# A change to a kernel

A Trainium2 kernel in raw Bass. Each change is traced through the code before it is run; then its result is given, and at the end why.

## The inputs

From the reference program:

~~~python
D_MODEL = 1024
BATCH = 1
SEQ = 512
DEPTH = 1
DEC_BATCH = 8
DEC_SEQ = 4
PAST_LEN = 1024
PAGE_SIZE = 128
GLA_HEADS = 4
GLA_DK = 64
GLA_DV = 128
GLA_GATE_RANK = 16
GLA_TAU = 16.0
GLA_CHUNK = 16
GLA_WIDTH = GLA_HEADS * GLA_DV
NSA_HEADS = 8
NSA_KV_GROUPS = 2
NSA_REP = NSA_HEADS // NSA_KV_GROUPS
NSA_DH = 64
NSA_WIDTH = NSA_HEADS * NSA_DH
KV_WIDTH = NSA_KV_GROUPS * NSA_DH
CMP_STRIDE = 16
CMP_LEN = 2 * CMP_STRIDE
SEL_BLOCK = 64
SEL_PER = SEL_BLOCK // CMP_STRIDE
SEL_TOP_N = 16
WINDOW = 512
Q_BLOCK = 64
D_FF = 2816
CONV_W = 3
RMS_EPS = 1e-6
BIG = 1e30
IN_SIZES = (GLA_HEADS * GLA_DK, GLA_HEADS * GLA_DK, GLA_WIDTH, GLA_GATE_RANK, GLA_WIDTH,
            NSA_WIDTH, KV_WIDTH, KV_WIDTH, KV_WIDTH, KV_WIDTH, KV_WIDTH, KV_WIDTH, 3 * NSA_HEADS)
D_IN = sum(IN_SIZES)
kernel_name = "hymba_gla_nsa_convffn_step"
~~~

The reference program's inputs, by name, type and shape:

~~~text
x_prompt: float32 [1, 512, 1024]
x_sample: float32 [8, 4, 1024]
cache_kv: float32 [1, 80, 128, 4, 2, 64]
cache_win: float32 [1, 8, 512, 2, 2, 64]
state_gla: float32 [1, 8, 4, 64, 128]
state_conv: float32 [1, 8, 2, 2816]
page_table: int32 [8, 8]
c_prompt: float32 [1, 1024]
c_sample: float32 [8, 1024]
norm1: float32 [1, 1024]
norm2: float32 [1, 1024]
w_ada: float32 [1, 1024, 6144]
b_ada: float32 [1, 6144]
w_in: float32 [1, 1024, 2856]
w_gla_a: float32 [1, 16, 256]
b_gla_a: float32 [1, 256]
gla_norm: float32 [1, 512]
q_norm: float32 [1, 64]
kc_norm: float32 [1, 64]
ks_norm: float32 [1, 64]
kw_norm: float32 [1, 64]
w_ck: float32 [1, 32, 64, 64]
w_cv: float32 [1, 32, 64, 64]
nsa_norm: float32 [1, 512]
w_out: float32 [1, 1024, 1024]
w_up: float32 [1, 1024, 2816]
w_gate: float32 [1, 1024, 2816]
conv_w: float32 [1, 3, 2816]
conv_b: float32 [1, 2816]
w_down: float32 [1, 2816, 1024]
~~~

## The kernel

This version passes the check below. Parts that the changes do not touch are left out, as marked.

~~~python
import math
from contextlib import ExitStack
import numpy as np
import concourse.bass as bass
from concourse import mybir
F32 = mybir.dt.float32
I32 = mybir.dt.int32
F32R = mybir.dt.float32r
ALU = mybir.AluOpType
ACT = mybir.ActivationFunctionType
AX = mybir.AxisListType
P = 128
# ... lines 13 to 15 left out
NB = 8
TS = 4
NS = NB * TS
TURNS = 2
SPT = NB // TURNS
# ... lines 21 to 23 left out
QT = SEQ // P
TILES = QT + 1
ROWS = [P] * QT + [NS]
PAST = 1024
PAGES = PAST // P
H = 4
DK = 64
DV = 128
CH = 16
NCH = P // CH
G = 2
R = 4
DH = 64
CMP = 32
CST = 16
NCP = SEQ // CST - 1
NCS = PAST // CST - 1
# ... lines 41 to 46 left out
SEQS = 1 + NB
BAND = 32
# ... lines 49 to 54 left out
STREAM = ([("a", n) for n in range(4)]
          + [("w", C_GA, 528), ("w", 0, 512), ("w", C_GV, 512),
# ... lines 57 to 63 stand in the diff
        if item[0] == "a":
            continue
        c0, width = item[1], item[2]
# ... lines 67 to 78 left out
def constant_columns():
    at, cols = 0, {}
    for name, width in (("ident", P), ("eps", 1), ("fold", BAND), ("tri", P), ("tri16", P), ("stri", NS), ("stri16", NS),
                        ("seqmask", NB), ("dist", SEQ), ("cbias", QT * G * R * 32), ("cmask", QT * 32),
# ... lines 83 to 89 left out
STATES = EC + NB * 2 * DV
def constants():
# ... lines 92 to 101 left out
    e = CST * np.arange(32)[None, None] + CMP - 1
# ... lines 103 to 138 left out
        at = self.base + self.n
# ... lines 140 to 148 left out
def hybrid_layer(nc, A, out, cst):
    scr_gate = nc.dram_tensor("scr_gate", (SPT, G * R, TS, 3, TURNS), F32, kind="Internal").ap()
    with ExitStack() as ctx:
# ... lines 152 to 157 left out
        bank = [twin[n][:, h, :] for n, h in ((0, 0), (0, 1), (1, 0), (1, 1), (2, 0), (3, 0), (3, 1), (2, 1))]
# ... lines 159 to 169 left out
        with ExitStack() as scope:
            feat, ring, z, gr, qk, room, cs = [scope.enter_context(nc.sbuf_tensor(n, sh, F32)) for n, sh in shapes.items()]
# ... lines 172 to 186 left out
        gss = sb("gss", [P, TILES, H + 1])
        table = sb("table", [1, NB * PAGES], I32)
        x = room[:, 14000:14000 + TILES * D].rearrange("p (t d) -> p t d", d=D)
        def at(a, *shape, rows=P):
            n = 1
            for s in shape:
                n *= s
            v = room[0:rows, a:a + n]
            if len(shape) == 2:
                return v.rearrange("p (a b) -> p a b", b=shape[1])
            if len(shape) == 3:
                return v.rearrange("p (a b c) -> p a b c", b=shape[1], c=shape[2])
            return v
        def const(name, rows=P):
            return cs[0:rows, CC[name][0]:CC[name][1]]
# ... lines 202 to 208 left out
        ident, eps = const("ident"), const("eps")
        zf = z[:, :, :].rearrange("p a b -> p (a b)")
        rf = ring[:, :, :].rearrange("p a b -> p (a b)")
        cond, cexp = at(0, P, rows=SEQS * KD), at(1024, P, rows=SEQS * KD)
        frows = qk[0:20, :, :].rearrange("p a b -> p (a b)")[:, 0:DF]
        rows = at(9984, P, rows=74)
# ... lines 215 to 223 left out
        gaT = at(5504, TOK, rows=17)
# ... lines 225 to 231 left out
        ebl, efac, ebs = at(8288, 2, QT), at(8296, 2, QT), at(8304, 2, NB)
        knew = at(18576, TILES, 4)
        ob, attS = at(8320, DV), at(8448, H, NS, rows=NS)
        own = at(12832, 2, NB, NS)
# ... lines 236 to 244 stand in the diff
        pt = [[at(4096 + (2 * n + g) * PTW, PTW) for g in range(G)] for n in range(2)]
        cpt = at(10752, G, SEQ)
# ... lines 247 to 249 left out
        cmn, crs = at(13152, QT * G * R), at(13184, QT * G * R)
        smn, srs, sfac = at(13216, 8), at(13224, 8), at(13232, 8)
# ... lines 252 to 269 stand in the diff
        qbd = zf[:, 6956:7084].rearrange("p (s g r) -> p s g r", s=SPT, g=G)
        pc, pb, peq = zf[:, 7084:7147], zf[:, 7147:7161], zf[:, 7161:7175]
        sqs, ors = zf[:, 5696:5824].rearrange("p (r n) -> p r n", r=R), zf[:, 5824:5856]
        spare = CC["tri"][0]
# ... lines 274 to 280 stand in the diff
        hacc, hrs = zf[:, 2 * TOK:3 * TOK], zf[:, 3 * TOK:4 * TOK]
        stmp = [at(18352, NS), zf[:, 1088:1088 + NS]]
        ys = [at(18352 + n * P, P, rows=NS) for n in range(6)] + [zf[0:NS, 8672 + n * P:8672 + (n + 1) * P] for n in range(2)]
        act = at(0, FT, TOK)
        cv = zf[:, 0:2 * TOK].rearrange("p (a b) -> p a b", a=2)
        cin = zf[:, 1088:1088 + 2 * NB * 6].rearrange("p (a b) -> p a b", a=2)
# ... lines 287 to 307 left out
        def down_tile(s, k):
            c = k // KD
            low, high = down_part(s, c)
            w = slice((k - PARTS[c][0]) * P, (k - PARTS[c][0] + 1) * P)
# ... lines 312 to 317 left out
        ada_out, ada_row, ada_t, mod_ok = map(sem, ("ada_out", "ada_row", "ada_t", "mod_ok"))
# ... lines 319 to 326 left out
        dec_ok, keyc_ok, att_out, att_ok, o_out, o_ok = map(
            sem, ("dec_ok", "keyc_ok", "att_out", "att_ok", "o_out", "o_ok"))
        ld_s0, vm_ok, sg_out, sg_ok = map(sem, ("ld_s0", "vm_ok", "sg_out", "sg_ok"))
# ... lines 330 to 366 left out
        DONE = []
        done_a = done_u = 0
        for n, item in enumerate(STREAM):
            mine = [u for u in UNITS if u[1] == n]
            done_a, done_u = done_a + (item[0] == "a"), done_u + len(mine)
            DONE.append((ada_out, done_a) if not mine else (sr_out, 3) if item[1] == C_GA
                        else (unit_out, done_u - (mine[0][0] == "t")))
        ROWED = [STREAM.index(w) for w in (("w", 0, 512), ("w", C_GA, 528), ("w", C_GV, 512), ("w", C_NQ, 512), ("w", C_KC, 512),
# ... lines 375 to 393 left out
        def norm_bank(k):
            return bank[(0, 1, 2, 3, 7, 4, 5, 0)[k]]
# ... lines 396 to 402 stand in the diff
            return arow[(0 if m < 4 else 2 if m < 8 else 4) + m % 2]
        def stream_slot(n):
            p = PLACE[n]
# ... lines 406 to 411 left out
            return ring[:, p, :] if p < 2 else zf[:, (p - 2) * SLOT:(p - 1) * SLOT]
        def loaded(n):
            if PLACE[n] >= 4:
                return ld_frows, 64 if PLACE[n] == 4 else 128
            return ld_place[PLACE[n]], 16 * PLACE[:n + 1].count(PLACE[n])
        KC2_DONE = DONE[ROWED[5]]
# ... lines 418 to 425 left out
        def piece_home(p):
# ... lines 427 to 429 left out
            half = slice(w // 3 * 512, (w // 3 + 1) * 512)
            blocks = slice(w // 3 * 32, (w // 3 + 1) * 32)
            return dTs[:, s, half] if w % 3 == 2 else dTc[w % 3][:, :, s, blocks]
        def piece_source(p):
            b = bank[piece_bank(p)][:, :]
            return b if p % 7 == 6 or p % 7 % 3 == 2 else b.rearrange("p (m j) -> p j m", j=CST)
# ... lines 436 to 450 left out
        def _(sp):
# ... lines 452 to 454 left out
            for name, first, n in (("norm1", 0, 8), ("norm2", 8, 8), ("b_ada", 16, 48), ("gla_norm", 66, 4)):
                sp.dma_start(rows[first:first + n, :],
                             A[name].rearrange("l (k p) -> (l k) p", p=P)).then_inc(ld_rows, 16)
            for name, row in (("kc_norm", 64), ("q_norm", 65)):
                for g in range(G):
                    sp.dma_start(rows[row:row + 1, g * DH:(g + 1) * DH], A[name]).then_inc(ld_rows, 16)
            nsa_rows = A["nsa_norm"].rearrange("l (g r d) -> (l r) g d", g=G, r=R)
            for g in range(G):
                sp.dma_start(rows[70:74, g * DH:(g + 1) * DH], nsa_rows[:, g, :]).then_inc(ld_rows, 16)
            w_ada = A["w_ada"].rearrange("l (k p) n -> (l p) k n", p=P)
            w_in = A["w_in"].rearrange("l (k p) n -> (l p) k n", p=P)
            def load_block_weights():
                for kv, name, ld in ((1, "w_cv", ld_wv), (0, "w_ck", ld_wk)):
                    halves = A[name][0].rearrange("(h j) d e -> h d j e", h=2)
                    for g in range(G):
                        for h in range(2):
# ... lines 471 to 476 stand in the diff
                    sp.wait_ge(xn_ok, TILES)
                if item == ("a", 7):
# ... lines 479 to 487 stand in the diff
                    sp.dma_start(cs[:, EC:STATES], cst[:, EC:STATES]).then_inc(ld_consts, 16)
                    break
                c0, width = (item[1] * 512, 512) if item[0] == "a" else item[1:]
                sp.dma_start(stream_slot(n)[:, 0:KD * width].rearrange("p (k n) -> p k n", k=KD),
                             (w_ada if item[0] == "a" else w_in)[:, :, c0:c0 + width]).then_inc(loaded(n)[0], 16)
# ... lines 493 to 534 left out
            sp.wait_ge(ada_out, 10)
            sp.wait_ge(st_gla, 32)
            for b in range(NB):
                load_keys(b, numbers.pop(b))
                if b < 2 or 3 <= b < NB - 2:
# ... lines 540 to 545 left out
            for n in range(KD):
# ... lines 547 to 557 left out
                if n >= 4:
                    sp.wait_ge(y_out, 1)
                    m, part = 10 + (n - 4) // 2, slice(n % 2 * 4, n % 2 * 4 + 4)
                    sp.dma_start(stream_slot(STREAM.index(("a", m))).rearrange("p (k n) -> p k n", k=KD)[:, part, :],
                                 w_ada[:, part, m * 512:(m + 1) * 512]).then_inc(ld_frows, 16)
# ... lines 563 to 580 left out
            def store_result(n):
                sp.wait_ge(res_ok[n % 2], 2 * (n // 2) + 2)
                col = slice(n * P, (n + 1) * P)
# ... lines 584 to 597 left out
            sp.wait_ge(st_gate, 16 * NB)
# ... lines 599 to 603 left out
        def _(pool):
# ... lines 605 to 610 left out
            for i, n in enumerate(SPLIT):
                pool.wait_ge(sr_out, ROW_NTH[ROWED.index(n)])
                for k in range(KD):
                    pool.wait_ge(u_high_ok, KD // 2 * i + k // 2 + 1)
                    raw = w_in_raw(n, k)
# ... lines 616 to 629 stand in the diff
            pool.wait_ge(gla_over, 1)
            pool.dma_start(out[7].rearrange("l b (p hh) d e -> (l hh d) b p e", p=2), s0).then_inc(st_gla, 16)
            pool.wait_ge(mx_act, TILES + 2)
            for t in range(TILES):
                for h in range(H):
                    og = z[0:ROWS[t], t, h * DV:(h + 1) * DV]
                    pool.tensor_scalar(og, og, gss[0:ROWS[t], t, h:h + 1], None, ALU.mult)
# ... lines 637 to 640 left out
            for r in range(R):
                for g in range(G):
                    pool.tensor_scalar(hb[:, 2 * r + g, :], const("dist"), const("slope")[:, g * R + r:g * R + r + 1], None,
                                       ALU.mult).then_inc(hb_ok, 1)
            pool.wait_ge(gate_ok, 1)
            for b in range(NB):
# ... lines 647 to 654 left out
            for b in range(NB):
                pool.dma_start(win_s[0, b, WIN - TS:WIN].rearrange("t a g d -> t (a g d)"),
                               z[b * TS:(b + 1) * TS, QT, Z_KW:Z_NG]).then_inc(st, 16)
            pool.wait_ge(st_gate, 16 * NB)
# ... lines 659 to 684 left out
            def square_sum(n):
                pool.wait_ge(mx_act, TILES + 4 + n)
                pool.tensor_tensor(hacc, hsq[0] if n == 1 else hacc, hsq[n % 2], ALU.add).then_inc(vm_ok, 1)
            for n in range(KD):
                pool.wait_ge(w_high_ok, n + 1)
                pool.tensor_tensor(rounded(w_low[n % 2]), w_raw[n % 2], high_part(w_high[n % 2]), ALU.subtract).then_inc(w_split, 1)
                if n >= 3:
                    if n > 3:
                        pool.wait_ge(vm_ok, NB + n - 3)
                    square_sum(n - 2)
            pool.wait_ge(vm_ok, NB + KD - 3)
# ... lines 696 to 702 left out
            for s in range(2):
                pool.wait_ge(y_ok[s], H)
            src, dst = per_seq(hT[:, :, SEQ:TOK]), per_seq(feat[:, :, SEQ:TOK])
            pool.tensor_tensor(dst, src, spread(gain[:, :, 1:SEQS], TS), ALU.mult).then_inc(vm_ok, 1)
            pool.wait_ge(mx_act, TILES + 4 + KD)
            pool.wait_ge(vm_ok, NB + KD - 1)
            pool.tensor_tensor(feat[:, :, SEQ:TOK], feat[:, :, SEQ:TOK], among(hrs[:, SEQ:TOK], KD), ALU.mult).then_inc(vm_ok, 1)
            pool.wait_ge(vm_ok, NB + KD)
            pool.tensor_tensor(dst, dst, spread(mod[:, 3 * KD:4 * KD, 1:SEQS], TS), ALU.add).then_inc(vm_ok, 1)
# ... lines 712 to 719 left out
        def _(pe):
            def flip(dst, src, n=P):
                return pe.transpose(dst, src, ident[0:n, 0:n])
            def keep_busy(b, n):
                for _ in range(n):
                    pe.matmul(bank[b][:, 0:2 * P].rearrange("p (a b) -> p a b", a=2), ident, among(ident, 2), start=True, stop=True)
            pe.wait_ge(ld_const, 16)
            pe.wait_ge(ld_rows, 16 * 10)
            flip(bank[0][:, 0:74], rows, 74).then_inc(cols_t, 1)
            pe.wait_ge(cexp_ok, 2)
            flip(bank[1][:, 0:KD * SEQS], cexp, KD * SEQS).then_inc(cT_t, 1)
            def norm_columns(turn, first, last):
                for k in range(first, last):
                    if k == 5 or k == 6:
                        pe.wait_ge(mod_ok, k - 2)
# ... lines 735 to 745 left out
            def ada_group(m):
                n = STREAM.index(("a", m))
                pe.wait_ge(*loaded(n))
                w = stream_slot(n)[:, 0:KD * 512].rearrange("p (k n) -> p k n", k=KD)
                if m == 4:
                    pe.wait_ge(unit_act, EARLY // 2)
                    pe.wait_ge(unit_dve, EARLY // 2)
                if m >= 2:
                    pe.wait_ge(mod_ok, m - 1)
                for k in range(KD):
                    band = slice((k % 4) * BAND, (k % 4 + 1) * BAND)
                    last = pe.matmul(ada_bank(m)[band, :], cT[:, k, :], w[:, k, :],
                                     start=(k < 4), stop=(k >= 4), skip_group_check=True)
                last.then_inc(ada_out, 1)
            def ada_flip(m):
                pe.wait_ge(ada_row, m + 1)
                for e in range(4):
                    last = pe.matmul(ada_bank(m)[:, e * SEQS:(e + 1) * SEQS], ada_rows(m)[:, e * P:(e + 1) * P],
                                     const("fold")[:, 0:SEQS], start=True, stop=True)
                last.then_inc(ada_t, 1)
            def unit_product(u):
                kind, n, dst, c0, width = UNITS[u]
                pe.wait_ge(*loaded(n))
                item = STREAM[n]
# ... lines 770 to 819 left out
            def sample_rows(r):
                n = ROWED[r]
                item = STREAM[n]
# ... lines 823 to 859 left out
            for u in range(EARLY):
# ... lines 861 to 874 left out
                if u == 3:
                    pe.wait_ge(feat_ok, 6)
                    pe.wait_ge(mod_ok, 4)
# ... lines 878 to 887 left out
            pe.wait_ge(mod_ok, 4)
# ... lines 889 to 914 left out
            for step in range(2 * QT):
                t, p, u = step // 2, step % 2, step % 2
                pe.wait_ge(keyc_ok, step + 1)
                for c in range(NCH):
                    for hh in range(2):
                        part = slice(hh * DK, (hh + 1) * DK)
                        seen = (c + 1) * CH
                        pe.matmul(bank[4 + hh][0:seen, c * CH:(c + 1) * CH], keyc[u][part, c, 0:seen],
                                  qe[part, p, t * P + c * CH:t * P + (c + 1) * CH], start=True, stop=True)
                flip(bank[4][:, 2 * P:3 * P], keyc[u][:, NCH - 1, :]).then_inc(att_out, 1)
                if step == 1:
                    ada_flip(5)
                    ada_group(6)
                if step == 6:
                    ada_flip(6)
                    pe.wait_ge(sr_ok, 7)
                    ada_group(7)
                unit_product(EARLY + 4 + step)
                if step == 4:
                    pe.wait_ge(mod_ok, 6)
                    sample_rows(5)
                if step == 0:
                    pe.wait_ge(mod_ok, 5)
                    keep_busy(2, 2)
                if step == 5:
                    pe.wait_ge(ada_row, 7)
                    keep_busy(2, 3)
                pe.wait_ge(att_ok, step + 1)
                if step >= 1:
                    pe.wait_ge(o_ok, step)
                for hh in range(2):
                    part, head = slice(hh * DK, (hh + 1) * DK), 2 * p + hh
                    v = z[:, t, head * DV:(head + 1) * DV]
                    dst = bank[6 + hh][:, 0:P]
                    pe.matmul(dst, att[:, u, hh, :], v, start=True, stop=(t == 0))
                    if t:
                        pe.matmul(dst, qg[part, p, t * P:(t + 1) * P], S[part, p, :], start=False, stop=True)
                for hh in range(2):
                    part, head = slice(hh * DK, (hh + 1) * DK), 2 * p + hh
                    last = pe.matmul(bank[6][part, 2 * P:3 * P], kdT[:, u, part],
                                     z[:, t, head * DV:(head + 1) * DV], start=True, stop=True)
                last.then_inc(o_out, 1)
            for h in range(H):
                p, part = h // 2, slice((h % 2) * DK, (h % 2 + 1) * DK)
                pe.matmul(bank[4 + h % 2][0:NS, p * NS:(p + 1) * NS], kes[part, p, :], qg[part, p, SEQ:TOK],
                          start=True, stop=True)
            pe.wait_ge(o_ok, 2 * QT)
            for p in range(2):
                last = flip(bank[6][0:NS, p * P:(p + 1) * P], kds[:, p, :])
            last.then_inc(sg_out, 1)
            unit_product(EARLY + 12)
            pe.wait_ge(sg_ok, 2)
            pe.wait_ge(ld_s0, 16)
            for h in range(H):
                pe.matmul(bank[4][h * NS:(h + 1) * NS, 0:DV], attS[:, h, :], z[0:NS, QT, h * DV:(h + 1) * DV],
                          start=True, stop=False, skip_group_check=True)
            for b in range(NB):
                for h in range(H):
                    part = slice(h % 2 * DK, (h % 2 + 1) * DK)
                    last = pe.matmul(bank[4][h * NS:(h + 1) * NS, 0:DV], own[part, h // 2, b, :], s0[part, b, h // 2, :],
                                     start=False, stop=(b == NB - 1), skip_group_check=True)
# ... lines 976 to 982 stand in the diff
                last = pe.matmul(bank[6][0:NS, h * DV:(h + 1) * DV], ident[:, rows_], ob, start=True, stop=True)
            last.then_inc(sg_out, 1)
            unit_product(EARLY + 14)
            for half in range(2):
                pe.wait_ge(vm_ok, NB // 2 * (half + 1))
# ... lines 988 to 997 stand in the diff
            pe.wait_ge(mod_ok, 8)
            for j, (c, b) in enumerate(((Z_KC, 1), (Z_VC, 3))):
# ... lines 1000 to 1006 stand in the diff
            for r in range(R):
                for t in range(QT):
# ... lines 1009 to 1013 left out
            def compress(dst, kv, keys, first=0, last=CST):
                for j in range(first, last):
                    for g in range(G):
                        part = slice(g * DH, (g + 1) * DH)
                        ins = pe.matmul(dst(g), wp[kv][part, j, :], keys(part, j),
                                        start=(j == 0), stop=(j == CST - 1), skip_group_check=True)
                return ins
            def fold(dst, raw):
                for h in range(2):
                    for g in range(G):
                        ins = pe.matmul(dst(slice(g * DH, (g + 1) * DH)), ident[:, h * DH:(h + 1) * DH], raw(g, h),
# ... lines 1025 to 1028 left out
            def compressed(kv, b):
                for j in range(CST):
                    for g in range(G):
                        part, band_ = slice(g * DH, (g + 1) * DH), slice(j % 4 * BAND, (j % 4 + 1) * BAND)
                        ins = pe.matmul(bank[b + g][band_, 0:P], kT[part, kv, j:j + CST * 31 + 1:CST], wp[kv][part, j, :],
                                        start=(j < 4), stop=(j >= CST - 4), skip_group_check=True)
                ins.then_inc(cmp_pe, 1)
            def selected_columns(c, b):
                for t in range(QT):
                    last = flip(bank[b][:, t * P:(t + 1) * P], z[:, t, c:c + P])
# ... lines 1039 to 1045 stand in the diff
            for h in range(2):
                for g in range(G):
                    last = pe.matmul(bank[4][g * DH:(g + 1) * DH, 0:NCP], praw[:, 0, g, h * DH:(h + 1) * DH],
                                     const("fold")[:, h:h + NCP], start=(h == 0), stop=(h == 1), skip_group_check=True)
            last.then_inc(cmp_pe, 1)
            for g in range(G):
                for h in range(2):
                    for r in range(R):
                        last = pe.matmul(bank[7][r * 32:r * 32 + 32 - h, g * DH:(g + 1) * DH],
# ... lines 1055 to 1072 stand in the diff
                    part = slice(g * DH, (g + 1) * DH)
                    last = pe.matmul(bank[4 + g][r * 32:(r + 1) * 32, :], kcn[part, :], qT[part, r, 0:SEQ],
# ... lines 1075 to 1110 left out
            def values(r, br):
# ... lines 1112 to 1115 left out
                for k in range(QT):
                    for g in range(G):
                        last = pe.matmul(bank[6 + r % 2][g * DH:(g + 1) * DH, k * P:SEQ],
                                         z[:, k, v0 + g * DH:v0 + (g + 1) * DH],
                                         pt[br][g][:, k * 384 + k * P:k * 384 + SEQ],
# ... lines 1121 to 1126 stand in the diff
            ada_group(9)
            keep_busy(6, 5)
            ada_flip(9)
            keep_busy(6, 4)
            pe.wait_ge(mod_ok, 10)
# ... lines 1132 to 1156 left out
            for k in range(H):
# ... lines 1158 to 1189 left out
            def sample_turn(u, following):
# ... lines 1191 to 1200 left out
                else:
                    pe.wait_ge(mx_ok, H)
# ... lines 1203 to 1217 left out
                fold(lambda part: bank[4][part, 0:SPT * NCS].rearrange("p (s n) -> p s n", s=SPT),
                     lambda g, h: draw[0][:, g, :, h:h + NCS]).then_inc(da_pe, 1)
# ... lines 1220 to 1223 left out
                compress(lambda g: v_raw[g], 1, blocks[1], 10, CST).then_inc(da_pe, 1)
                if not following:
                    flip(bank[0][:, 0:P], dacc[:, 0:P]).then_inc(mx_t, 1)
# ... lines 1227 to 1234 left out
                pe.matmul(bank[4][0:PR, 128:128 + NCS], const("group", PR), pc, start=True, stop=True).then_inc(da_pe, 1)
                fold(lambda part: bank[3][part, 0:SPT * NCS].rearrange("p (s n) -> p s n", s=SPT),
                     lambda g, h: draw[1][:, g, :, h:h + NCS]).then_inc(da_pe, 1)
# ... lines 1238 to 1285 left out
            flip(bank[2][:, 0:P], dacc[:, P:2 * P]).then_inc(mx_t, 1)
# ... lines 1287 to 1319 left out
            def result_flips(n):
                s = n % 2
                pe.wait_ge(y_ok[s], H + n // 2 + 1)
# ... lines 1323 to 1376 left out
            pe.wait_ge(mod_ok, 12)
# ... lines 1378 to 1400 left out
        def _(act_eng):
# ... lines 1402 to 1494 left out
            for step in range(2 * QT):
# ... lines 1496 to 1499 left out
                if step == 0:
                    a.wait_ge(ada_out, 6)
# ... lines 1502 to 1507 left out
            def squares(job, src):
                if job >= 2:
                    a.wait_ge(qss_ok, job - 1)
                buf = sqj[job % 2][0:src.shape[0], 0:512]
                if len(src.shape) == 3:
                    buf = buf[:, 0:src.shape[1] * src.shape[2]].rearrange("p (a b) -> p a b", b=src.shape[2])
                a.activation(buf, src, ACT.Square).then_inc(qsq_ok, 1)
            a.wait_ge(unit_dve, 9)
            a.wait_ge(o_ok, 2 * QT)
            for t in range(TILES):
                squares(t, z[0:ROWS[t], t, Z_Q:Z_KC])
            for t in range(QT):
                squares(TILES + t, z[:, t, 0:512])
            a.wait_ge(unit_dve, 11)
            squares(TILES + QT, z[:, 0:QT, Z_KS:Z_KS + P])
            a.wait_ge(qss_ok, TILES + QT + 1)
            steps.mark(a.activation(gss[:, 0:QT, 0:H], gss[:, 0:QT, 0:H], ACT.Ln, bias=eps, scale=1.0 / DV))
            steps.link(a.activation(sq[:, :, 0:10], sq[:, :, 0:10], ACT.Ln, bias=eps, scale=1.0 / DH))
            a.activation(gss[:, 0:QT, 0:H], gss[:, 0:QT, 0:H], ACT.Exp, scale=-0.5)
# ... lines 1527 to 1529 left out
            a.wait_ge(unit_dve, 14)
            LATE_JOBS = TILES + QT + 1
# ... lines 1532 to 1538 stand in the diff
            a.wait_ge(q_t, R + 1)
            a.activation(qT[:, :, SEQ:TOK], bank[0][:, 0:R * NS].rearrange("p (r n) -> p r n", r=R), ACT.Copy,
                         scale=qgain[:, 0:1]).then_inc(qT_ok, 1)
            a.wait_ge(qss_ok, LATE_JOBS + 3)
            steps.mark(a.activation(gss[0:NS, QT, 0:H], gss[0:NS, QT, 0:H], ACT.Ln, bias=eps[0:NS], scale=1.0 / DV))
            steps.mark(a.activation(knew[:, 0:QT, 0:G], knew[:, 0:QT, 0:G], ACT.Ln, bias=eps, scale=1.0 / DH))
            steps.link(a.activation(knew[0:NS, QT, :], knew[0:NS, QT, :], ACT.Ln, bias=eps[0:NS], scale=1.0 / DH))
            a.activation(gss[0:NS, QT, 0:H], gss[0:NS, QT, 0:H], ACT.Exp, scale=-0.5).then_inc(mx_act, TILES + 1)
# ... lines 1547 to 1550 left out
            def ada_row_out(m):
                a.wait_ge(ada_out, m + 1)
                a.activation(ada_rows(m), ada_bank(m)[:, :], ACT.Copy).then_inc(ada_row, 1)
# ... lines 1554 to 1560 left out
            ada_row_out(9)
# ... lines 1562 to 1642 left out
            def squared(n):
                a.wait_ge(y_ok[n % 2], n // 2 + 1)
                if n >= 2:
                    a.wait_ge(vm_ok, NB + max(n - 2, 1))
# ... lines 1647 to 1670 left out
            for k in range(KD):
                if k == 2:
                    a.wait_ge(vm_ok, NB + KD + 1)
# ... lines 1674 to 1716 left out
        def _(v):
# ... lines 1718 to 1739 left out
            def norm(turn):
                first = 3 * KD * turn
                v.wait_ge(mod_ok, 4 if turn == 0 else 12)
# ... lines 1743 to 1755 left out
            def ada_row_out(m):
                v.wait_ge(ada_out, m + 1)
                v.tensor_copy(ada_rows(m), ada_bank(m)[:, :]).then_inc(ada_row, 1)
            def mod_group(m):
                v.wait_ge(ada_t, m + 1)
                v.tensor_tensor(mod[:, 4 * m:4 * m + 4, :],
                                ada_bank(m)[:, 0:4 * SEQS].rearrange("p (e c) -> p e c", c=SEQS),
                                spread(cols[:, 16 + 4 * m:20 + 4 * m], SEQS), ALU.add).then_inc(mod_ok, 1)
# ... lines 1764 to 1852 left out
            for step in range(2 * QT):
                t, p, u = step // 2, step % 2, step % 2
                v.wait_ge(att_out, step + 1)
                for hh in range(2):
                    v.tensor_tensor(att[:, u, hh, :], bank[4 + hh][:, 0:P], const("tri"), ALU.mult)
# ... lines 1858 to 1861 left out
                for hh in range(2):
                    h = 2 * p + hh
                    v.tensor_copy(z[:, t, h * DV:(h + 1) * DV], bank[6 + hh][:, 0:P])
                U = bank[6][:, 2 * P:3 * P]
                if t == 0:
                    v.tensor_scalar(S[:, p, :], U, efac[:, p, t:t + 1], None, ALU.mult).then_inc(o_ok, 1)
                else:
                    link(v.tensor_scalar(utmp, U, efac[:, p, t:t + 1], None, ALU.mult))
                    v.scalar_tensor_tensor(out=S[:, p, :], in0=S[:, p, :], scalar=ebl[:, p, t:t + 1], in1=utmp,
                                           op0=ALU.mult, op1=ALU.add).then_inc(o_ok, 1)
                if step in (1, 6):
                    mod_group(5 if step == 1 else 6)
                    ada_row_out(6 if step == 1 else 7)
# ... lines 1875 to 1878 left out
            v.tensor_copy(bass.AP(tensor=first.tensor, offset=first.offset, ap=[first.ap[0], [NB * NS, 2], [NS + TS, NB], [1, TS]]),
                          per_seq(qg[:, :, SEQ:TOK]))
            v.wait_ge(sg_out, 1)
            for hh in range(2):
                last = v.tensor_tensor(attS[:, hh::2, :], bank[4 + hh][0:NS, 0:2 * NS].rearrange("p (h n) -> p h n", h=2),
                                       among(const("stri", NS), 2), ALU.mult)
            last.then_inc(sg_ok, 1)
            v.tensor_copy(kdsT, bank[6][0:NS, 0:2 * P].rearrange("p (h n) -> p h n", h=2)).then_inc(sg_ok, 1)
# ... lines 1887 to 1895 left out
            for t in range(QT):
                square_sums(TILES + t, gss[:, t, 0:H], P, H, DV)
            square_sums(TILES + QT, sq[:, 0:QT, 8:10], P, QT, G, DH)
            v.wait_ge(sg_out, 2)
            v.tensor_copy(ob, bank[4][:, 0:DV]).then_inc(sg_ok, 1)
            v.wait_ge(ld_s0, 16)
            for p in range(2):
                link(v.tensor_tensor(s0[:, :, p, :], s0[:, :, p, :], spread(ebs[:, p, :], DV), ALU.mult))
            v.wait_ge(qrs_ok, 1)
            for t in range(TILES):
                m = ROWS[t]
                src = z[0:m, t, Z_Q:Z_KC].rearrange("p (g r d) -> p g r d", g=G, r=R)
                dst = qn[t][0:m].rearrange("p (r g d) -> p g r d", g=G, r=R)
                rs = sq[0:m, t, 0:8].rearrange("p (g r) -> p g r", g=G)
# ... lines 1910 to 1921 stand in the diff
            last.then_inc(gla_over, 1)
            v.memset(nss[:, 0:1], 0.0).then_inc(hb_free, 1)
            LATE_JOBS = TILES + QT + 1
            square_sums(LATE_JOBS, knew[:, 0:QT, 0:G], P, QT, G, DH)
            square_sums(LATE_JOBS + 1, knew[0:NS, QT, :], NS, 2 * G, DH)
            square_sums(LATE_JOBS + 2, gss[0:NS, QT, 0:H], NS, H, DV)
# ... lines 1928 to 1934 stand in the diff
                    last = v.tensor_copy(praw[:, kv, g, :], bank[b + g][:, 0:P])
                last.then_inc(cmp_dve, 1)
# ... lines 1937 to 1947 left out
            for j in range(2):
                for t in range(QT):
# ... lines 1950 to 1955 stand in the diff
                                   op0=ALU.mult, op1=ALU.mult).then_inc(cmp_dve, 1)
            v.wait_ge(cmp_pe, 4)
# ... lines 1958 to 1961 left out
            v.tensor_copy(cpt[:, 0, :], bank[4][:, :]).then_inc(cpt_ok, 1)
            v.wait_ge(k_t, 4)
# ... lines 1964 to 1969 stand in the diff
            for g in range(G):
                last = v.tensor_tensor(csc[:, :, g * P:(g + 1) * P], bank[4 + g][:, :].rearrange("p (t n) -> p t n", t=QT),
                                       const("cbias").rearrange("p (t n) -> p t n", t=QT)[:, :, g * P:(g + 1) * P], ALU.add)
# ... lines 1973 to 1980 left out
            def block_weights():
# ... lines 1982 to 1984 left out
                steps.mark(v.tensor_tensor(opening, opening, among(const("cmask")[:, 0:32], G * R), ALU.mult))
# ... lines 1986 to 1989 left out
                mod_group(9)
# ... lines 1991 to 2019 left out
            def out_columns(r):
                v.wait_ge(pv_out, 2 * r + 2)
                v.tensor_scalar(feat[:, H + r, 0:SEQ], bank[6 + r % 2][:, :], cols[:, 70 + r:71 + r], None,
# ... lines 2023 to 2040 left out
            for r in range(R):
                v.tensor_tensor(feat[:, H + r, 0:SEQ], feat[:, H + r, 0:SEQ], orr, ALU.mult).then_inc(mx_ok, 1)
# ... lines 2043 to 2048 left out
            def queries(u):
                for g in range(G):
                    part = slice(g * DH, (g + 1) * DH)
# ... lines 2052 to 2058 left out
            def raw_output(u):
                for g in range(G):
                    part, first = slice(g * DH, (g + 1) * DH), SEQ + u * SPT * TS
# ... lines 2062 to 2064 left out
            def sample_turn(u, following):
# ... lines 2066 to 2068 left out
                v.tensor_tensor(dwin[:, 0:WIN], bank[7][0:PR, :], const("wbias", PR), ALU.add).then_inc(da_dve, 1)
# ... lines 2070 to 2072 left out
                v.tensor_copy(draw[0].rearrange("p g s m -> p g (s m)"), twin[1][:, :, 0:256]).then_inc(da_dve, 1)
# ... lines 2074 to 2088 left out
                v.tensor_copy(draw[1].rearrange("p g s m -> p g (s m)"), wide[:, :, 0:256]).then_inc(da_dve, 1)
# ... lines 2090 to 2148 left out
            v.tensor_tensor(sqs, feat[:, H:KD, SEQ:TOK], feat[:, H:KD, SEQ:TOK], ALU.mult).then_inc(mxq_ok, 1)
            link(v.tensor_tensor(feat[:, H:KD, SEQ:TOK], feat[:, H:KD, SEQ:TOK], spread(cols[:, 66 + H:66 + KD], NS), ALU.mult))
            v.wait_ge(mx_act, TILES + 3)
            v.tensor_tensor(feat[:, H:KD, SEQ:TOK], feat[:, H:KD, SEQ:TOK], among(ors, R), ALU.mult).then_inc(mx_ok, 2)
# ... lines 2153 to 2237 left out
~~~

## The check

Each version is built for the chip and then run in the instruction-level simulator with its race detector on. The run must end, and the outputs must be finite and agree with the reference within bounds. A version can fail by a data race, a semaphore race, a deadlock, NaN or inf, wrong values, a read of memory that it has not written, or a refusal by the build. The simulator fills memory that was never written with NaN and refuses most reads of bytes that still belong to an earlier tile.

## Change 1, to the kernel above

~~~diff
--- before.py
+++ after.py
@@ -57,7 +57,7 @@
              ("w", C_NQ, 512), ("w", C_KC, 512), ("a", 4), ("a", 5), ("a", 6),
              ("w", C_KC + 512, C_END - C_KC - 512), ("a", 7), ("a", 8), ("a", 9), ("a", 10), ("a", 11)])
 SLOT = KD * 528
-PLACE = [0, 1, 2, 3, 0, 1, 0, 1, 4, 0, 0, 1, 1, 0, 0, 0, 5, 6]
+PLACE = [0, 1, 2, 3, 0, 1, 0, 1, 4, 0, 0, 1, 1, 0, 1, 1, 5, 6]
 def projection_units():
     units = []
     for n, item in enumerate(STREAM):
@@ -236,9 +236,10 @@
         S = at(0, 2, DV)
         att, kdT, kdsT, utmp = at(256, 2, 2, P), at(768, 2, P), at(1024, 2, P, rows=NS), at(1280, DV)
         s0 = cs[:, EC:EC + NB * 2 * DV].rearrange("p (b q e) -> p b q e", b=NB, q=2)
-        vm = [at(6048, 4, H * DV, rows=NS), at(9696, 4, H * DV, rows=NS)]
+        kdm = at(6048, NB, 2 * P, rows=NS)
+        og = at(9696, H * DV, rows=NS)
         wga = at(11264, 256, rows=17)
-        wp = [rf[:, SLOT + 2048 * kv:SLOT + 2048 * (kv + 1)].rearrange("p (j e) -> p j e", j=CST) for kv in range(2)]
+        wp = [rf[:, 2048 * kv:2048 * (kv + 1)].rearrange("p (j e) -> p j e", j=CST) for kv in range(2)]
         praw = at(12128, 2, G, P)
         hb = at(0, 2 * R, SEQ)
         osq = [hb[:, 2 * r, :] for r in range(R)]
@@ -252,18 +253,18 @@
         orr = z[:, 3, Z_Q:Z_Q + SEQ]
         ones = at(18432, P)
         sc = [z[:, n, Z_Q:Z_Q + SEQ] for n in range(4)] + [feat[:, n, 0:SEQ] for n in range(4)]
-        kpage = [at(14336, 3072), rf[:, 0:3072]]
+        kpage = [at(14336, 3072), rf[:, SLOT:SLOT + 3072]]
         kwin = [at(17408, 4, P), at(17920, 4, P), at(18608, 4, P)]
         def key_page(b, n):
             if KEY_SLOT[b] < 2:
                 return kpage[KEY_SLOT[b]][:, n * 384:(n + 1) * 384]
-            return rf[:, 3072 + n * 384:3072 + (n + 1) * 384] if n < 3 \
+            return rf[:, SLOT + 3072 + n * 384:SLOT + 3072 + (n + 1) * 384] if n < 3 \
                 else cs[:, CC["tri"][0] + (n - 3) * 384:CC["tri"][0] + (n - 2) * 384]
         vpage = [zf[:, 1024 * n:1024 * (n + 1)].rearrange("p (n c) -> p n c", n=PAGES) for n in range(SPT)]
         vwin = [gr[:, n, 0:4 * P].rearrange("p (t c) -> p t c", c=P) for n in range(SPT)]
         dTc = [at(4096 * kv, CST, SPT, PAST // CST) for kv in range(2)]
         dTs, dTw = at(8192, SPT, PAST), at(12288, SPT, WIN)
-        draw = [v.rearrange("p (g s m) -> p g s m", g=G, s=SPT) for v in (rf[:, 3328:3840], at(18608, 512))]
+        draw = [v.rearrange("p (g s m) -> p g s m", g=G, s=SPT) for v in (rf[:, SLOT + 3328:SLOT + 3840], at(18608, 512))]
         dsel, dwin = zf[:, 4096:4096 + PAST + NS], zf[:, 5152:5152 + WIN + NS]
         kraw, dksq, dkrs, dkcn, dvT = [zf[:, 5696 + 252 * n:5948 + 252 * n].rearrange("p (s n) -> p s n", s=SPT) for n in range(5)]
         dvc = zf[0:NCS, 5696:6208].rearrange("p (s n) -> p s n", s=SPT)
@@ -274,7 +275,7 @@
         dpt = cs[:, spare:spare + 15 * PR].rearrange("p (k n) -> p k n", k=15)
         pg = cs[:, spare + 15 * PR:spare + 15 * PR + NCS]
         drop, dsm, gdec = at(18560, NSEL), at(18576, 20), at(18596, 3, TURNS)
-        dacc = rf[:, 3072:3328]
+        dacc = rf[:, SLOT + 3072:SLOT + 3328]
         xt, xst = at(8192, QT, D), at(12288, D, rows=NS)
         hT = at(14000, KD, TOK)
         hsq = [zf[:, n * TOK:(n + 1) * TOK] for n in range(2)]
@@ -396,7 +397,7 @@
         def normed(turn, k):
             return (fe_ok, 4 * turn + k // 2 + 1) if k % 2 else (feat_ok, 6 * turn + k // 2 + 1)
         def ada_bank(m):
-            return bank[(4 if m < 4 else 2 if m < 9 else 6 if m < 10 else 5) + m % 2]
+            return bank[(4 if m < 4 else 2 if m < 8 else 3 if m < 9 else 6 if m < 10 else 5) + m % 2]
         def ada_rows(m):
             if m >= 10:
                 return zf[:, 6400 + (m - 10) * 512:6400 + (m - 9) * 512]
@@ -471,6 +472,9 @@
                             sp.dma_start(wp[kv][g * DH:(g + 1) * DH, :, h * DH:(h + 1) * DH], halves[h]).then_inc(ld, 16)
             for n, item in enumerate(STREAM):
                 former = [m for m in range(n) if PLACE[m] == PLACE[n]]
+                if item == ("a", 8):
+                    sp.wait_ge(ada_out, 8)
+                    load_block_weights()
                 if former and PLACE[n] < 5:
                     sp.wait_ge(*DONE[former[-1]])
                 if PLACE[n] == 4:
@@ -479,9 +483,6 @@
                     sp.wait_ge(unit_out, 23)
                     sp.wait_ge(ld_consts, 16)
                     sp.dma_start(cs[:, STATES:CW], cst[:, STATES:CW]).then_inc(ld_consts, 16)
-                if item == ("a", 9):
-                    sp.wait_ge(*KC2_DONE)
-                    load_block_weights()
                 if item == ("a", 10):
                     sp.wait_ge(st_gla, 32)
                     sp.wait_ge(ld_consts, 32)
@@ -616,14 +617,9 @@
                     ins = pool.tensor_tensor(rounded(raw), raw, high_part(w_in_high(n, k)), ALU.subtract)
                 ins.then_inc(u_split, 1)
             pool.wait_ge(ld_consts, 16)
-            pool.wait_ge(o_ok, 2 * QT)
-            for b in range(NB // 2):
-                pool.tensor_scalar(vm[0][:, b, :], z[0:NS, QT, 0:H * DV], const("seqmask", NS)[:, b:b + 1], None,
-                                   ALU.mult).then_inc(vm_ok, 1)
-            pool.wait_ge(sg_out, 2)
-            for b in range(NB // 2):
-                pool.tensor_scalar(vm[1][:, b, :], z[0:NS, QT, 0:H * DV],
-                                   const("seqmask", NS)[:, NB // 2 + b:NB // 2 + b + 1], None,
+            pool.wait_ge(sg_ok, 2)
+            for b in range(NB):
+                pool.tensor_scalar(kdm[:, b, :], kdsT.rearrange("p h n -> p (h n)"), const("seqmask", NS)[:, b:b + 1], None,
                                    ALU.mult).then_inc(vm_ok, 1)
             pool.wait_ge(o_ok, 2 * QT)
             pool.dma_start(out[6].rearrange("l b (p hh) d e -> (l b hh d) p e", p=2), S).then_inc(st_gla, 16)
@@ -976,7 +972,6 @@
             last.then_inc(sg_out, 1)
             unit_product(EARLY + 13)
             ada_flip(7)
-            ada_group(8)
             pe.wait_ge(sg_ok, 3)
             for h in range(H):
                 rows_ = slice(h * NS, (h + 1) * NS)
@@ -988,10 +983,12 @@
                 if half:
                     pe.wait_ge(sg_ok, 4)
                     keep_busy(6, 2)
-                for h in range(H):
-                    p, part = h // 2, slice((h % 2) * DK, (h % 2 + 1) * DK)
-                    last = pe.matmul(bank[4 + 2 * half + p][part, :], kdsT[:, p, part],
-                                     vm[half][:, :, h * DV:(h + 1) * DV], start=True, stop=True)
+                for b in range(NB // 2):
+                    for h in range(H):
+                        p, part = h // 2, slice((h % 2) * DK, (h % 2 + 1) * DK)
+                        last = pe.matmul(bank[4 + 2 * half + p][part, b * DV:(b + 1) * DV],
+                                         kdm[:, NB // 2 * half + b, p * P + part.start:p * P + part.stop],
+                                         z[0:NS, QT, h * DV:(h + 1) * DV], start=True, stop=True)
                 last.then_inc(sg_out, 1)
             pe.wait_ge(unit_act, 15)
             pe.wait_ge(unit_dve, 14)
@@ -1000,7 +997,6 @@
                 for t in range(QT):
                     last = flip(bank[b][:, t * P:(t + 1) * P], z[:, t, c:c + P])
                 last.then_inc(k_t, 1)
-            ada_flip(8)
             pe.wait_ge(gla_over, 1)
             keep_busy(4, 1)
             pe.wait_ge(qn_ok, TILES)
@@ -1039,7 +1035,6 @@
                 last.then_inc(k_t, 1)
             pe.wait_ge(ld_wv, 64)
             compressed(1, 6)
-            keep_busy(4, 3)
             pe.wait_ge(ld_wk, 64)
             compressed(0, 4)
             pe.wait_ge(cmp_dve, 2)
@@ -1055,18 +1050,19 @@
                                          const("fold")[:, h:32], praw[:, 1, g, h * DH:(h + 1) * DH],
                                          start=(h == 0), stop=(h == 1), skip_group_check=True)
             last.then_inc(cmp_pe, 1)
+            ada_group(8)
             pe.wait_ge(ld_consts, 32)
             pe.wait_ge(cmp_dve, 3)
             pe.matmul(bank[6][:, 0:NCP], const("pair"), ksq[:, 0:NCP], start=True, stop=True).then_inc(cmp_pe, 1)
-            keep_busy(3, 4)
+            keep_busy(1, 2)
             pe.wait_ge(kv_ok, 1)
-            pe.wait_ge(mod_ok, 9)
             selected_columns(Z_KS, 1)
             selected_columns(Z_KW, 2)
             pe.wait_ge(qT_ok, R + 1)
             for j, c in enumerate((Z_KS, Z_KW)):
                 last = flip(bank[0][:, j * NS:(j + 1) * NS], z[0:NS, QT, c:c + P], NS)
             last.then_inc(k_t, 1)
+            ada_flip(8)
             pe.wait_ge(cmp_dve, 4)
             for r in range(R):
                 for g in range(G):
@@ -1121,6 +1117,7 @@
                                          start=False, stop=(br == 1 and k == QT - 1), skip_group_check=True)
                 last.then_inc(pv_out, 1)
             pe.wait_ge(kT_ok, 5)
+            pe.wait_ge(mod_ok, 9)
             scores(0)
             scores(1)
             pe.wait_ge(cmp_dve, 5)
@@ -1532,7 +1529,7 @@
             squares(LATE_JOBS, z[:, 0:QT, Z_KW:Z_KW + P])
             squares(LATE_JOBS + 1, z[0:NS, QT, Z_KS:Z_KW + P].rearrange("p (a b) -> p a b", b=P)[:, 0:3:2, :])
             a.wait_ge(sg_ok, 4)
-            squares(LATE_JOBS + 2, z[0:NS, QT, 0:512])
+            squares(LATE_JOBS + 2, og)
             for r in range(R):
                 a.wait_ge(q_t, r + 1)
                 a.activation(qT[:, r, 0:SEQ], bank[4 + r][:, :], ACT.Copy, scale=qgain[:, 0:1]).then_inc(qT_ok, 1)
@@ -1910,12 +1907,12 @@
                 v.tensor_tensor(dst, src, spread(rs, DH), ALU.mult).then_inc(qn_ok, 1)
             unit_out_of_bank(EARLY + 13)
             mod_group(7)
-            ada_row_out(8)
             v.wait_ge(sg_out, 3)
-            v.wait_ge(vm_ok, NB)
-            v.tensor_copy(z[0:NS, QT, 0:H * DV], bank[6][0:NS, :]).then_inc(sg_ok, 1)
+            v.tensor_copy(og, bank[6][0:NS, :]).then_inc(sg_ok, 1)
             for half in range(2):
                 v.wait_ge(sg_out, 4 + half)
+                if half:
+                    v.tensor_copy(z[0:NS, QT, 0:H * DV], og)
                 for p in range(2):
                     part = s0[:, 4 * half:4 * half + 4, p, :]
                     last = v.tensor_tensor(part, part, bank[4 + 2 * half + p][:, :].rearrange("p (b e) -> p b e", b=4), ALU.add)
@@ -1928,7 +1925,6 @@
             for j, b in enumerate((1, 3)):
                 v.wait_ge(k_t, j + 1)
                 v.tensor_copy(kT[:, j, 0:SEQ], bank[b][:, :]).then_inc(kT_ok, 1)
-            mod_group(8)
             for kv, b in ((1, 6), (0, 4)):
                 v.wait_ge(cmp_pe, 2 - kv)
                 for g in range(G):
@@ -1950,6 +1946,7 @@
                     v.tensor_tensor(prompt[j][:, t], prompt[j][:, t], among(kgain[:, j, :], G), ALU.mult)
                 last = v.tensor_tensor(sample[j], sample[j], among(kgain[0:NS, j, :], G), ALU.mult)
             last.then_inc(kv_ok, 1)
+            ada_row_out(8)
             v.memset(kcn[:, NCP:32], 0.0)
             v.wait_ge(cmp_act, 1)
             v.scalar_tensor_tensor(out=kcn[:, 0:NCP], in0=kcn[:, 0:NCP], scalar=cols[:, 64:65], in1=krs[:, 0:NCP],
@@ -1964,6 +1961,7 @@
             v.tensor_copy(kT[:, 3, 0:SEQ], bank[2][:, :]).then_inc(kT_ok, 1)
             v.wait_ge(k_t, 5)
             v.tensor_copy(kT[:, 2:4, SEQ:TOK], bank[0][:, 0:2 * NS].rearrange("p (j n) -> p j n", j=2)).then_inc(kT_ok, 1)
+            mod_group(8)
             v.wait_ge(ld_consts, 48)
             every = csc.rearrange("p t (h n) -> p (t h) n", n=32)
             v.wait_ge(cs_out, 2)
~~~

### Trace

**Step 1. Hunks.**
- PLACE: stream items 14 (a8) and 15 (a9) move from place 0 to place 1.
- `vm` is removed. `kdm` takes room columns 6048–8096 and `og` takes 9696–10208. `wp` moves to ring slot 0.
- `kpage[1]`, key pages of slot 2, `draw[0]` and `dacc` move to ring slot 1.
- `ada_bank(8)` goes from bank 2 to bank 3.
- SP: the block-weight load moves from a9 to a8, and its wait becomes `ada_out` 8.
- Pool: masks `kdsT` instead of z; `vm_ok` still counts.
- PE: `ada_group(8)` and `ada_flip(8)` move later; the state products split per sequence; `keep_busy` calls and the `mod_ok` 9 wait change.
- ACT: the late square reads `og`.
- DVE: `og` copy, z copy at half 1, `ada_row_out(8)` and `mod_group(8)` move; the `vm_ok` wait goes.

**Step 2. Stream slots.** Items: a0–a3 are 0–3, w are 4–8, a4–a6 are 9–11, the last w is 12, a7–a11 are 13–17. New PLACE puts 0, 4, 6, 9, 10, 13 in slot 0 and 1, 5, 7, 11, 12, 14, 15 in slot 1.
- a8: `former[-1]` is 12, so SP waits `DONE[12]`, the last product of that w. `loaded(14)` is 16·6 = 96 on `ld_place[1]`, and the DMA increments that same semaphore.
- a9: `former[-1]` is 14. That item has no units, so DONE is `(ada_out, 9)`. `loaded(15)` is 112. Counts agree.

**Step 3. Block weights in slot 0.** `wp` spans 0–4096, SLOT is 4224, so a8 at 4224 is clear of it. The last slot 0 tenant is a7, read by `ada_group(7)`. Can the DMA overtake it? `sp.wait_ge(ada_out, 8)` counts eight groups on PE, the eighth being m = 7. Matmuls complete in program order on TensorE (the Trainium skill's page "TensorE: Matmul & The Clock Gate"), so slot 0 is free.

**Step 4. SP cycle.** SP stops at a8 until group 7 is done; group 7 runs at step 6 and needs item 13, issued earlier. SP then stops at a9 until `ada_group(8)`. That group needs `loaded(14)`, `mod_ok` 7 and, ahead of it, `ld_wv`, `ld_wk` 64 and `cmp_dve` 2. The weights were issued before a8. No item after a9 is needed: `ld_consts` 32 comes from the a7 turn, and 48 is waited by DVE only after `mod_group(8)`. No cycle closes here.

**Step 5. Key pages in slot 1.** Page n = 2 ends at SLOT + 3072 + 1152 = 8448, which is 2·SLOT: the same offset from its slot's end as before. `dacc` and `draw[0]` keep their relative offsets. Pages are loaded after `sp.wait_ge(ada_out, 10)`, so a9's weights have been read. `wp` stays untouched in slot 0 for the sample turns by every printed line. Other ring users in left-out lines cannot be checked.

**Step 6. kdm.** Pool waits `sg_ok` 2. DVE raises it on the `kdsT` copy, after `attS` raised 1. So `kdsT` is written before the read. `kdm` occupies the old `vm[0]` columns; `gaT` ends at 5504 + 544 = 6048, and `ebl` starts at 8288. The old write there waited `o_ok` 8; `sg_ok` 2 follows `sg_out` 1, which follows that wait, so the new order is stronger. Operands are SBUF, partitions 0–31, legal for Pool. `vm_ok` reaches 8 = NB, as later waits `NB + ...` expect.

**Step 7. Products.** First trip: half 0, b = 0, h = 0: bank 4, partitions 0–63, columns 0–128, weights `kdm[:, 0, 0:64]`, moving z head 0. Middle: half 0, b = 2, h = 3: bank 5, partitions 64–127, columns 256–384, weights `kdm[:, 2, 192:256]`. Last: half 1, b = 3, h = 3: bank 7, `kdm[:, 7, 192:256]`. Masking the keys or the values gives the same sum over a sequence's four tokens.

Does `start=True` for b = 1 harm b = 0? The PSUM page says bits are cleared, not data; each output is a single matmul, so nothing accumulates. Values are right. Bank 4 is free by `sg_ok` 3, and banks 6 and 7 are written after `sg_ok` 4.

**Step 8. og and z on DVE.** Can the z copy overwrite values PE still reads? It stands under `if half`, after `v.wait_ge(sg_out, 5)`, raised by the last matmul of half 1. No.

Can z ← og read a stale `og`? The Vector engine page says the pipeline flush does not make a same-engine read after write safe. PE takes `sg_ok` 4 before half 1, and `sg_out` 5 follows it; `sg_ok` 4 is the completion of the `og` copy. The wait orders it.

Removed `vm_ok` NB protected z against Pool; Pool no longer reads z there.

**Step 9. Readers of the late z.** Pool's normalisation comes after `pool.wait_ge(gla_over, 1)`, raised on DVE after the z copy. Its local `og` is a local of that function and does not disturb ACT's or DVE's name in the printed lines. ACT reads `og` after `sg_ok` 4, shape [32, 512]. Who reuses 9696–10208 next? If PTW is 1664, `pt[1][1]` covers it. DVE takes `square_sums(LATE_JOBS + 2)`, which needs ACT's square, before its later writes. `rows` at 9984 was consumed at the start.

**Step 10. ada 8 in bank 3.** Earlier bank 3 users: `ada_flip(7)`, closed by `mod_ok` 8; the Z_VC flips, read by DVE's `kT` copy. PE waits `cmp_dve` 2, raised by DVE after that copy, so group 8 meets no open read. `keep_busy(1, 2)` writes bank 1, whose `kT` copy is earlier still on DVE.

DVE `ada_row_out(8)` waits `ada_out` 9; PE `ada_flip(8)` waits `ada_row` 9. ACT's row 9 needs `ada_out` 10, later on PE, so it cannot meet that wait. DVE `mod_group(8)` waits `ada_t` 9, and PE waits `mod_ok` 9 before `scores(0)`. Printed lines in between use banks 0, 1, 2, 4, 5, 6.

**Step 11. Cycle between PE and DVE.** DVE raises `kv_ok`, then blocks on `ada_out` 9. PE issues group 8 before `cmp_dve` 3 and `kv_ok`, so it arrives. PE `ada_flip(8)` comes after the `k_t` 5 flips; DVE takes `k_t` 5, then `mod_group(8)`. PE's `cmp_dve` 4 comes after `ada_row_out(8)` on DVE. All advance. Bank 2, formerly guarded by `mod_ok` 9, last held group 6, closed by `mod_ok` 8.

**Step 12. Left open.** `arow[4]` is now alive later, beside the key normalisation. Its address is in left-out lines, as are PE lines 1075–1110.

**Step 13. Weighing.** No printed line shows a fault. The riskiest new access is DVE's overwrite of z from `og`, closed by `v.wait_ge(sg_out, 4 + half)` with PE's `sg_ok` 4. Remaining risk is a race on `arow[4]` or a ring user not printed. The forecast is a pass.

Verdict before the run: it passes the check (chance of passing: 72 in 100).

### Result

The version passed the check.

## Why change 1 passed

A near version failed with a data race:

~~~text
RaceCondition: Single-core race (core 0)
READ(ring) without proper synchronization with prior op WRITE(ring) that updates ld_k10 to 80, but this READ only waited on ld_k10 >= 64. The prior op is SDMA packets on HWDGE queue of SP (qSPDynamicHW) engines 0,1,2,3,4,5,6,7,8,9,10,11,12,13,14,15 (#86 on engine 0).
Prior Instruction I-731 :  SP DMACopy out=[dt.float32@ring_set:[[8448, 128], [1, 384]], R64[SP_bcreg0_lo:SP_bcreg0_hi]] in=[dt.float32@in_cache_kv_dram_set:R[SP_tmp_729][[512, 128], [1, 384]], R64[SP_bcreg0_lo:SP_bcreg0_hi]] queue=qSPDynamicHW mode=Copy oob_is_err=True cce_op=AluOpType.bypass single_packet=False ant_dge_precooked=True  update:S[ld_k10]+=16
[cut]
~~~

From that version to this one:

~~~diff
--- before.py
+++ after.py
@@ -254,10 +254,10 @@
         ones = at(18432, P)
         sc = [z[:, n, Z_Q:Z_Q + SEQ] for n in range(4)] + [feat[:, n, 0:SEQ] for n in range(4)]
-        kpage = [at(14336, 3072), rf[:, 0:3072]]
+        kpage = [at(14336, 3072), rf[:, SLOT:SLOT + 3072]]
         kwin = [at(17408, 4, P), at(17920, 4, P), at(18608, 4, P)]
         def key_page(b, n):
             if KEY_SLOT[b] < 2:
                 return kpage[KEY_SLOT[b]][:, n * 384:(n + 1) * 384]
-            return rf[:, 3072 + n * 384:3072 + (n + 1) * 384] if n < 3 \
+            return rf[:, SLOT + 3072 + n * 384:SLOT + 3072 + (n + 1) * 384] if n < 3 \
                 else cs[:, CC["tri"][0] + (n - 3) * 384:CC["tri"][0] + (n - 2) * 384]
         vpage = [zf[:, 1024 * n:1024 * (n + 1)].rearrange("p (n c) -> p n c", n=PAGES) for n in range(SPT)]
@@ -265,5 +265,5 @@
         dTc = [at(4096 * kv, CST, SPT, PAST // CST) for kv in range(2)]
         dTs, dTw = at(8192, SPT, PAST), at(12288, SPT, WIN)
-        draw = [v.rearrange("p (g s m) -> p g s m", g=G, s=SPT) for v in (rf[:, 3328:3840], at(18608, 512))]
+        draw = [v.rearrange("p (g s m) -> p g s m", g=G, s=SPT) for v in (rf[:, SLOT + 3328:SLOT + 3840], at(18608, 512))]
         dsel, dwin = zf[:, 4096:4096 + PAST + NS], zf[:, 5152:5152 + WIN + NS]
         kraw, dksq, dkrs, dkcn, dvT = [zf[:, 5696 + 252 * n:5948 + 252 * n].rearrange("p (s n) -> p s n", s=SPT) for n in range(5)]
@@ -276,5 +276,5 @@
         pg = cs[:, spare + 15 * PR:spare + 15 * PR + NCS]
         drop, dsm, gdec = at(18560, NSEL), at(18576, 20), at(18596, 3, TURNS)
-        dacc = rf[:, 3072:3328]
+        dacc = rf[:, SLOT + 3072:SLOT + 3328]
         xt, xst = at(8192, QT, D), at(12288, D, rows=NS)
         hT = at(14000, KD, TOK)
~~~

The easiest break is slot 0 of `ring`. This change puts `wp` at `rf[:, 2048 * kv:2048 * (kv + 1)]`, columns 0 to 4096, and the sample turns still read it through `compress`.

The near version left `kpage[1]` at `rf[:, 0:3072]`, the slot-2 key pages from 3072 to 4224, `draw[0]` at 3328 to 3840 and `dacc` at 3072 to 3328. All of them overlap `wp`. Its message blames an SP copy into `ring`, row stride 8448 (2·SLOT) and 384 wide, which is one key page. A READ had waited only for 64, while that write raises `ld_k10` to 80.

The READ is not named and `ld_k10` is not a printed name. It is likely `compress` reading `wp`. The blamed write raises `ld_k10` by 16 to 80, so at 16 a load it is the fifth on that semaphore, and the READ had waited for only four.

`kpage = [at(14336, 3072), rf[:, SLOT:SLOT + 3072]]` and the three matching edits prevent this: those buffers lie in 4224 to 8448, past `wp`'s end. The kernel before the change kept them apart the other way round, with `wp` at SLOT. The rule comes from the message: a compute instruction's read and a DMA's write that share bytes need synchronization between them. Slot 1 is free of a9's weights by then, because key loads follow `sp.wait_ge(ada_out, 10)`.

On a chip. No chip run of this version is shown, and a pass in the simulator leaves that open.

The trace in hindsight. The forecast was right. Step 5 decided it: it put the key pages, `dacc` and `draw[0]` in slot 1 and noted that `wp` stays untouched in slot 0, though it did not spell out the overlap that a stay in slot 0 would have made. Recounted: 96 and 112 on `ld_place[1]`, page end 8448, `kdm` 6048 to 8096. Step 9 guessed PTW as 1664, and steps 5 and 12 left ring users, the address of `arow[4]` and further PE lines open because they are not printed; the pass settles those for the checker only.

To carry over. When a change moves long-lived weights into another slot of a shared buffer, recompute the column range of every fixed view of that buffer, and check that none filled during the weights' life overlaps them.
